# A change to a kernel

A Trainium2 kernel in Tile. Each change is traced through the code before it is run; then its result is given, and at the end why.

## The inputs

From the reference program:

~~~python
D_MODEL = 1024
BATCH = 1
SEQ = 512
DEPTH = 2
MEM_TOKENS = 256
N_BRANCH = 4
BRANCH_DIM = 512
CONV_DIM = 512
CONV_WIDTH = 3
DSA_HEADS = 8
DSA_HEAD_DIM = 64
IDX_HEADS = 8
IDX_DIM = 64
TOPK_MAX = 256
Q_BLOCK = 128
HG_HEADS = 4
HG_DK = 128
HG_DV = 128
HG_CHUNK = 64
MEM_HEADS = 4
MEM_HEAD_DIM = 128
ROPE_THETA = 500000.0
ROT_DIM = DSA_HEAD_DIM // 4
FFN_DIM = ((8 * D_MODEL // 3 + 255) // 256) * 256
EPS = 1e-6
SPLIT_SIZES = (CONV_DIM, CONV_DIM, CONV_DIM,
               DSA_HEADS * DSA_HEAD_DIM, DSA_HEAD_DIM, DSA_HEAD_DIM,
               IDX_HEADS * IDX_DIM, IDX_DIM, IDX_HEADS,
               HG_HEADS * HG_DK, HG_HEADS * HG_DK, HG_HEADS * HG_DV, HG_HEADS * HG_DV,
               MEM_HEADS * MEM_HEAD_DIM,
               N_BRANCH * D_MODEL)
IN_COLS = sum(SPLIT_SIZES)
kernel_name = 'hybrid_gated_conv_dsa_hgrn2_mem'
_drawn_inputs = setup_inputs
def setup_inputs(seed: int = 0) -> dict:
    key = jax.random.key(seed)
    ks = jax.random.split(key, 20)
    f32 = jnp.float32
    def nrm(k, shape, scale):
        return jax.random.normal(k, shape, f32) * scale
    def gain(k, shape):
        return 1.0 + 0.02 * jax.random.normal(k, shape, f32)
    return {
        'x': nrm(ks[0], (BATCH, SEQ, D_MODEL), 1.0),
        'mem': nrm(ks[1], (BATCH, MEM_TOKENS, D_MODEL), 1.0),
        'positions': jnp.broadcast_to(jnp.arange(SEQ, dtype=jnp.int32), (BATCH, SEQ)),
        'norm_mix': gain(ks[2], (DEPTH, D_MODEL)),
        'w_in': nrm(ks[3], (DEPTH, D_MODEL, IN_COLS), D_MODEL ** -0.5),
        'conv_w': nrm(ks[4], (DEPTH, CONV_WIDTH, CONV_DIM), CONV_WIDTH ** -0.5),
        'dsa_q_norm': gain(ks[5], (DEPTH, DSA_HEAD_DIM)),
        'dsa_k_norm': gain(ks[6], (DEPTH, DSA_HEAD_DIM)),
        'hgrn_lower_bounds': nrm(ks[7], (DEPTH, HG_HEADS * HG_DK), 0.5),
        'hgrn_out_norm': gain(ks[8], (DEPTH, HG_DV)),
        'mem_norm': gain(ks[9], (D_MODEL,)),
        'mem_w_kv': nrm(ks[10], (DEPTH, D_MODEL, 2 * MEM_HEADS * MEM_HEAD_DIM), D_MODEL ** -0.5),
        'mem_q_norm': gain(ks[11], (DEPTH, MEM_HEAD_DIM)),
        'mem_k_norm': gain(ks[12], (DEPTH, MEM_HEAD_DIM)),
        'w_lift': nrm(ks[13], (DEPTH, N_BRANCH, BRANCH_DIM, D_MODEL), BRANCH_DIM ** -0.5),
        'w_out': nrm(ks[14], (DEPTH, D_MODEL, D_MODEL), D_MODEL ** -0.5),
        'norm_ffn': gain(ks[15], (DEPTH, D_MODEL)),
        'ffn_w_up': nrm(ks[16], (DEPTH, D_MODEL, 2 * FFN_DIM), D_MODEL ** -0.5),
        'ffn_w_down': nrm(ks[17], (DEPTH, FFN_DIM, D_MODEL), FFN_DIM ** -0.5),
    }
def setup_inputs(seed=0):
    import zlib
    import numpy as np
    out = dict(_drawn_inputs(seed))
    spreads = {}
    factors = {'dsa_q_norm': 8.0,
     'dsa_k_norm': 8.0,
     'hgrn_lower_bounds': 4.192,
     'hgrn_out_norm': 5.98,
     'mem_norm': 8.0,
     'mem_q_norm': 8.0,
     'mem_k_norm': 8.0,
     'norm_ffn': 2.704}
    for name, (base, spread) in spreads.items():
        noise = np.random.default_rng([zlib.crc32(name.encode()), seed]).standard_normal(out[name].shape)
        drawn = base * np.exp(spread * noise) if base else spread * noise
        out[name] = __import__('jax').numpy.asarray(drawn.astype(out[name].dtype))
    for name, factor in factors.items():
        out[name] = (out[name] * factor).astype(out[name].dtype)
    return out
~~~

## The kernel

This version passes the check below. Parts that the changes do not touch are left out, as marked.

~~~python
import math
from contextlib import ExitStack
from itertools import chain, cycle
import numpy as np
import concourse.bass as bass
import concourse.tile as tile
from concourse import mybir
from concourse.masks import make_identity
from concourse._compat import with_exitstack
F32 = mybir.dt.float32
F32R = mybir.dt.float32r
I32 = mybir.dt.int32
# ... lines 13 to 17 left out
P = 128
S = 512
NT = S // P
D = 1024
KD = D // P
DEPTH = 2
MEM = 256
HD = 64
ROT = 16
# ... lines 27 to 37 left out
AHEAD = 3000
# ... lines 39 to 41 left out
AT_BUFS = 2
# ... lines 43 to 46 left out
W_BUFS, RAW_BUFS, G_BUFS, PT_BUFS, PR_BUFS = 4, 3, 4, 2, 5
# ... lines 48 to 60 left out
def hybrid_trunk(ctx: ExitStack, tc: tile.TileContext, x, mem, positions, norm_mix, w_in, conv_w,
# ... lines 62 to 65 left out
    consts = ctx.enter_context(tc.tile_pool(name="consts", bufs=1))
    start = ctx.enter_context(ExitStack())
    state = ctx.enter_context(tc.tile_pool(name="state", bufs=1))
    wpool = ctx.enter_context(tc.tile_pool(name="weights", bufs=2))
    psx = ctx.enter_context(ExitStack())
    bank = {}
    def mixer_banks():
        psx.close()
        pm = psx.enter_context(tc.tile_pool(name="pmm", bufs=MM_BUFS, space=PSUM, reuse_waits="tile"))
        pa = psx.enter_context(tc.tile_pool(name="pat", bufs=2, space=PSUM, reuse_waits="tile"))
        bank.update(mm=lambda: pm.tile([P, 512], F32, name="mm"),
                    at=lambda: pa.tile([P, 512], F32, name="at", bufs=AT_BUFS),
# ... lines 78 to 86 left out
    sp = start.enter_context(tc.tile_pool(name="start", bufs=1))
# ... lines 88 to 92 left out
    def A(dst, src, func, **kw):
        names = tables.get(func, ())
        name = table["set"] if table["set"] in names else next(iter(names), None)
        if name is not None and name != table["set"]:
            load = act.preload_act_table_set(name)
            for u in table["users"]:
                tc.add_manual_dep(load.ins, u.name, order, reason="table set")
            table.update(set=name, load=load.ins, users=[])
        i = act.activation(dst, src, func, **kw)
        if name is not None:
            tc.add_manual_dep(i.ins, table["load"].name, order, reason="table set")
            table["users"].append(i.ins)
        return i
    def mm_ps():
        return bank["mm"]()
    def at_ps():
        return bank["at"]()
# ... lines 110 to 114 left out
    ident = consts.tile([P, P], F32, name="ident")
    make_identity(nc, ident)
    ones_d = consts.tile([P, P], F32, name="ones_d")
    dve.memset(ones_d, 1.0 / D)
# ... lines 119 to 126 left out
    neg = consts.tile([P, 1], F32, name="neg")
    dve.memset(neg, NONC)
    causal_bias = consts.tile([P, P], F32, name="causal_bias")
    dve.memset(causal_bias, 0.0)
    pool.affine_select(causal_bias, causal_bias, pattern=[[-1, P]], compare_op=OP.is_ge, fill=OFF,
                       base=0, channel_multiplier=1)
    future = consts.tile([P, P], U8, name="future")
    dve.tensor_scalar(future, causal_bias, 0.0, None, op0=OP.is_lt)
    tri_f = sp.tile([P, P], F32, name="tri_f")
    dve.memset(tri_f, 1.0)
    pool.affine_select(tri_f, tri_f, pattern=[[1, P]], compare_op=OP.is_ge, fill=0.0, base=0,
                       channel_multiplier=-1)
    tri = consts.tile([P, P], U8, name="tri")
    dve.tensor_copy(tri, tri_f)
    ps = tr_ps()
    for _ in range(WARM):
        pe.matmul(ps[:, :P], ones_d, ones_d, start=True, stop=True)
    rows_m = sp.tile([KD, P], F32, name="rows_m")
    rows = sp.tile([P, P], F32, name="rows")
    n_rows = 70
# ... lines 147 to 155 stand in the diff
                    (32, conv_w.rearrange("l w (c p) -> (l w c) p", p=P)),
                    (56, hgrn_lower_bounds.rearrange("l (c p) -> (l c) p", p=P)),
                    (64, hgrn_out_norm), (66, mem_q_norm), (68, mem_k_norm)):
        (nc.scalar if lo < 56 else nc.gpsimd).dma_start(rows[lo:lo + src.shape[0], :], src)
    prm_m = consts.tile([P, KD], F32, name="prm_m")
    prm = consts.tile([P, n_rows], F32, name="prm")
    first = {}
    def parameters(dst, src, n):
        ps = at_ps()
        pe.transpose(ps[:, :n], src[:n, :], ident[:n, :n])
        return A(dst, ps[:, :n], AF.Copy)
    def behind(i, *names):
        for n in names:
            tc.add_manual_dep(i.ins, first[n].ins.name, order, reason="first work")
    def g_mix(l, c):
        return prm[:, l * KD + c:l * KD + c + 1]
    def g_ffn(l, c):
        return prm[:, 16 + l * KD + c:16 + l * KD + c + 1]
    def g_mem(c):
        return prm_m[:, c:c + 1]
    def g_conv(l, w, c):
        i = 32 + (l * 3 + w) * 4 + c
        return prm[:, i:i + 1]
    def col(i):
        return prm[:, i:i + 1]
    gq_b, gk_b = [], []
    for l in range(DEPTH):
        a = sp.tile([P, HD], F32, name=f"gq_raw{l}")
        nc.gpsimd.dma_start(a, bass.AP(tensor=dsa_q_norm.tensor, offset=dsa_q_norm.offset + l * HD,
# ... lines 185 to 189 left out
        nc.gpsimd.dma_start(b, bass.AP(tensor=dsa_k_norm.tensor, offset=dsa_k_norm.offset + l * HD,
                                       ap=[[0, P], [1, HD]]))
        gk_b.append(b)
    def rstd(dst, ms, y, a):
        A(y, ms, AF.Ln, bias=eps[:, 0:1])
        A(y, y, AF.Exp, scale=-0.5, bias=half[:, 0:1])
        i = A(a, y, AF.Square, scale=2.0)
        dve.scalar_tensor_tensor(a, ms, EPS, a, op0=OP.add, op1=OP.mult)
        dve.scalar_tensor_tensor(dst, a, 3.0, y, op0=OP.subtract, op1=OP.mult, reverse0=True)
        return i
    def rstd_into(dst, ms, scratch, n):
        rstd(dst, ms, scratch(n), scratch(n))
    def small(n, name="small", bufs=12):
        return consts.tile([P, 8], F32, name=name, bufs=bufs)[:, :n]
    def sigmoid(dst, z, e):
        A(e, z, AF.Abs)
        A(e, e, AF.Exp, scale=-1.0)
        A(e, e, AF.Ln, bias=one[:, 0:1])
        dve.scalar_tensor_tensor(e, z, 0.0, e, op0=OP.min, op1=OP.subtract)
        A(dst, e, AF.Exp)
    class Chunk:
        def __init__(self, src, kt, n):
            self.kt, self.step = kt, min(kt, 1024 // n)
            raw = wpool.tile([P, 2048], F32, name="w_raw", bufs=RAW_BUFS)[:, :kt * n].rearrange("p (k n) -> p k n", n=n)
            halves = first.get("n", 0) < 2
            first["n"] = first.get("n", 0) + 1
# ... lines 216 to 221 stand in the diff
            self.parts = []
            for k in range(0, kt, self.step):
                e = min(kt, k + self.step)
                m = (e - k) * n
# ... lines 226 to 232 stand in the diff
        def at(self, k):
            hi, lo = self.parts[k // self.step][1:]
            return hi[:, k % self.step, :], lo[:, k % self.step, :]
        def tile(self, k, j):
            hi, lo = self.at(k)
            return hi[:, j * P:(j + 1) * P], lo[:, j * P:(j + 1) * P]
    def wchunk(src, kt, n):
        return Chunk(src, kt, n)
    def pair(a, k, s=slice(None)):
        return a[0][:, k, s], a[1][:, k, s]
    def features(w, a, js, k0=0, kt=None, pss=None):
        kt = w.kt if kt is None else kt
        pss = [mm_ps() for _ in js] if pss is None else pss
        for ks, _, _ in w.parts:
            for j, ps in zip(js, pss):
                for k in ks:
                    mm3(ps, w.tile(k, j), pair(a, k0 + k), k0 + k == 0, k0 + k == kt - 1)
        return pss
    def tokens(w, a, t, ps, k0=0, kt=None):
        kt = w.kt if kt is None else kt
        for k in range(k0, k0 + w.kt):
            mm3(ps, pair(a, k, slice(t * P, (t + 1) * P)), w.at(k - k0), k == 0, k == kt - 1)
    def mm3(ps, a, b, first, last, go_on=False):
        ah, al = a
# ... lines 257 to 263 stand in the diff
        return (state.tile([P, KD, S], F32R, name="h_hi", bufs=1),
                state.tile([P, KD, S], F32R, name="h_lo", bufs=1))
    def h_chunk(h, ssq, c, gain, xs):
        A(h[0][:, c, :], xs, AF.Copy, scale=gain)
        dve.scalar_tensor_tensor(h[1][:, c, :], xs, gain, f(h[0][:, c, :]), op0=OP.mult, op1=OP.subtract)
        if ssq is not None:
            square(ssq, c, xs)
    def like(a, b):
        return a.rearrange("p (a b) -> p a b", b=P) if len(b.shape) > len(a.shape) else a
    def square(ssq, c, xs):
        if c == 0:
            A(ssq, xs, AF.Square)
        else:
            sq = state.tile([P, S], F32, name="sq", bufs=2)
            A(like(sq, xs), xs, AF.Square)
            dve.tensor_add(ssq, ssq, sq)
    def new_ssq():
        return state.tile([P, S], F32, name="ssq", bufs=1)
    def scratch512(n):
        return state.tile([P, S], F32, name="sq", bufs=2)[:, :n]
    def norm_feature(ssq):
        ps = tr_ps()
        pe.matmul(ps, ones_d, ssq, start=True, stop=True)
# ... lines 287 to 290 left out
        ps = tr_ps()
# ... lines 292 to 296 left out
    def steps(*gens):
        gens = list(gens)
        while gens:
            for g in list(gens):
                if next(g, gens) is gens:
                    gens.remove(g)
# ... lines 303 to 306 left out
    def rope_tables():
# ... lines 308 to 310 left out
        ps = tr_ps()
        pe.transpose(ps[:, :NT], pos_f, ident[:NT, :NT])
# ... lines 313 to 322 left out
        def nearest(dst, src, scale):
            dve.tensor_scalar(dst, src, scale, None, op0=OP.mult)
            dve.tensor_scalar(dst, dst, 1.5 * 2.0 ** 23, None, op0=OP.add)
            dve.tensor_scalar(dst, dst, -1.5 * 2.0 ** 23, None, op0=OP.add)
        n, q, qa, y2, sn, cs, t1 = (tt(f"rope{i}") for i in range(7))
# ... lines 328 to 333 left out
        dve.scalar_tensor_tensor(qa, q, -1.0, q, op0=OP.mult, op1=OP.max)
        dve.tensor_mul(y2, r, r)
        for dst, top in ((sn, 9), (cs, 10)):
            dve.tensor_scalar(dst, y2, -1.0 / (top * (top - 1)), 1.0, op0=OP.mult, op1=OP.add)
            for k in range(top - 2, 1, -2):
                dve.tensor_mul(dst, dst, y2)
                dve.tensor_scalar(dst, dst, -1.0 / (k * (k - 1)), 1.0, op0=OP.mult, op1=OP.add)
        dve.tensor_mul(sn, sn, r)
        dve.tensor_scalar(n, qa, -1.0, 2.0, op0=OP.mult, op1=OP.add)
        dve.tensor_mul(q, q, n)
        dve.tensor_scalar(qa, qa, -1.0, 1.0, op0=OP.mult, op1=OP.add)
        for d, u, v, op in ((sin2, sn, cs, OP.add), (cos2, cs, sn, OP.subtract)):
            dve.tensor_mul(y2, u, qa)
            dve.tensor_mul(t1, v, q)
            dve.tensor_tensor(y2, y2, t1, op=op)
            for hf in range(2):
                dve.tensor_copy(d[:, :, hf * 8:hf * 8 + 8], y2.rearrange("p (a b) -> p a b", b=ROT // 2))
    h = new_h()
    mem_ss = small(2, name="mem_ss", bufs=1)
    mem_r = small(2, name="mem_r", bufs=1)
# ... lines 354 to 382 stand in the diff
        yield
        xin = sp.tile([P, NT, D], F32, name="xin")
        for hf in range(2):
            behind(nc.sync.dma_start(xin[:, 2 * hf:2 * hf + 2, :],
                                     x[0, hf * 2 * P:(hf + 1) * 2 * P, :].rearrange("(t p) d -> p t d", p=P)), "load")
            if hf == 0:
                yield
        xs = small(NT, "xs", 1)
# ... lines 391 to 397 stand in the diff
            ps = tr_ps()
            for t in range(NT):
                pe.transpose(ps[:, t * P:(t + 1) * P], xin[:, t, c * P:(c + 1) * P], ident)
            A(xc[:, c, :], ps, AF.Copy)
            h_chunk(h, None, c, g_mix(0, c), xc[:, c, :])
            if c % 2:
                nc.scalar.dma_start(x_dram[:, c - 1:c + 1, :], xc[:, c - 1:c + 1, :])
        yield
        ps = tr_ps()
        for t in range(NT):
            diag = sp.tile([P, P], F32, name="diag", bufs=2)
            dve.tensor_scalar(diag, ident, r_t[:, t:t + 1], float(P), op0=OP.mult, op1=OP.mult)
            pe.matmul(ps[:, t * P:(t + 1) * P], ones_h, diag, start=True, stop=True)
        A(r_b, ps, AF.Copy)
        norms.extend((r_t, r_b))
    def mem_kv(l):
        kv = sp.tile([P, 4, 2, 2, MEM], F32R, name="kv", bufs=1)
        for half in range(2):
            pss = [mm_ps() for _ in range(2)]
            for k0 in (0, 4):
                w = wchunk(mem_w_kv[l][k0 * P:(k0 + 4) * P, half * 512:(half + 1) * 512], 4, 512)
# ... lines 419 to 426 stand in the diff
                for t in range(2):
                    ps = pss[t].rearrange("p (h d) -> p h d", d=P)
                    hi, lo = (kv[:, :, 1, e, t * P:(t + 1) * P] for e in range(2))
                    with tc.high_priority(offset=AHEAD):
                        A(hi, ps, AF.Copy, scale=mem_r[:, t:t + 1])
                        dve.scalar_tensor_tensor(lo, ps, mem_r[:, t:t + 1], f(hi), op0=OP.mult, op1=OP.subtract)
            else:
                kus = [sp.tile([P, 4, P], F32, name="ku", bufs=2) for _ in range(2)]
                ms, r = small(8), small(8, "mk_r", 2)
                for t, ku in enumerate(kus):
                    with tc.high_priority(offset=AHEAD):
                        A(ku.rearrange("p a b -> p (a b)"), pss[t], AF.Copy)
                for t, ku in enumerate(kus):
                    sq = scratch512(S).rearrange("p (a b) -> p a b", b=P)
                    A(sq, ku, AF.Square, scale=P ** -0.5)
                    dve.tensor_reduce(ms[:, 4 * t:4 * t + 4], sq, axis=AX.X, op=OP.add)
                dve.tensor_mul(ms, ms, mem_r2)
                rstd_into(r, ms, small, 8)
                dve.tensor_mul(r, r, mem_r8)
                for t, ku in enumerate(kus):
                    dve.tensor_mul(ku, ku, r[:, 4 * t:4 * t + 4, None].to_broadcast([P, 4, P]))
                for q in range(2):
                    ps = tr_ps()
                    for j in range(2):
                        for t in range(2):
                            pe.transpose(ps[:, (2 * j + t) * P:(2 * j + t + 1) * P], kus[t][:, 2 * q + j, :], ident)
                    ps = ps.rearrange("p (a b) -> p a b", b=MEM)
                    hi, lo = (kv[:, 2 * q:2 * q + 2, 0, e, :] for e in range(2))
                    A(hi, ps, AF.Copy, scale=col(68 + l))
# ... lines 456 to 463 stand in the diff
    nllb = consts.tile([P, H4], F32, name="nllb")
    inv = consts.tile([P, H4], F32, name="inv")
    a0, a1 = prm[:, 56:60], prm[:, 60:64]
    mx, e0, e1, sm, z0 = (small(H4, name=f"lb{i}", bufs=1) for i in range(5))
    dve.tensor_max(mx, a0, a1)
    dve.tensor_sub(e0, a0, mx)
    dve.tensor_sub(e1, a1, mx)
    A(e0, e0, AF.Exp)
    A(e1, e1, AF.Exp)
    dve.tensor_add(sm, e0, e1)
    dve.reciprocal(sm, sm)
    dve.tensor_mul(e0, e0, sm)
    dve.tensor_mul(e1, e1, sm)
    dve.tensor_add(e1, e0, e1)
    dve.tensor_sub(e1, e1, e0)
    dve.tensor_scalar(mx, e1, 2.0 ** -60, None, op0=OP.max)
    A(mx, mx, AF.Ln)
    dve.tensor_scalar(z0, e1, 0.0, OFF, op0=OP.is_le, op1=OP.mult)
    dve.tensor_add(llb, mx, z0)
# ... lines 483 to 486 left out
    def mixer(l, h, norms, cm, cf):
# ... lines 488 to 498 left out
        def after(i, n, m):
            if n == 2 and m == 0:
                for j in (i.ins, table["load"]):
                    tc.add_manual_dep(j, marks["y"].ins.name, order, reason="recurrence's end first")
        def lift(n, y, merged, last=None):
            def gates(m):
                gw = wchunk(w_in[l][:, C_GATE + n * D + m * P:C_GATE + n * D + (m + 2) * P], KD, 256)
                gs = [gate_tile()[:, :S] for _ in range(2)]
                for g, ps in zip(gs, features(gw, h, (0, 1))):
                    with tc.high_priority(offset=AHEAD):
# ... lines 509 to 511 left out
                    else:
                        after(A(g, g, AF.Tanh, scale=0.5), n, m)
# ... lines 514 to 516 left out
            for m in range(0, KD, 2):
                if look:
                    gs, ahead = ahead, gates(m + 2) if m + 2 < KD else None
# ... lines 520 to 523 left out
                for i in range(2):
                    g, pl = gs[i], pls[i]
                    with tc.high_priority(offset=AHEAD):
# ... lines 527 to 533 left out
                    if last is not None:
                        last(m + i)
                yield
# ... lines 537 to 544 left out
        def script(steps, gens):
            for c in steps:
# ... lines 547 to 557 left out
        def conv_branch(y):
            for c2 in range(2):
                us = [gate_tile(), gate_tile()]
                w = wchunk(w_in[l][:, C_AX + c2 * 256:C_AX + (c2 + 1) * 256], KD, 256)
                for u, ps in zip(us, features(w, h, (0, 1))):
                    pool.memset(u[:, 0:2], 0.0)
                    with tc.high_priority(offset=AHEAD):
                        dve.tensor_mul(u[:, 2:], ps, r_b)
                yield
                w = wchunk(w_in[l][:, C_AC + c2 * 256:C_AC + (c2 + 1) * 256], KD, 256)
                for j, ps in enumerate(features(w, h, (0, 1))):
                    c, u = 2 * c2 + j, us[j]
                    v = gate_tile()[:, :S]
                    with tc.high_priority(offset=AHEAD):
                        dve.tensor_mul(v, ps, r_b)
                    dve.tensor_mul(u[:, 2:], u[:, 2:], v)
                    A(v, u[:, 0:S], AF.Copy, scale=g_conv(l, 0, c))
# ... lines 575 to 577 left out
                yield
                w = wchunk(w_in[l][:, C_AB + c2 * 256:C_AB + (c2 + 1) * 256], KD, 256)
                for j, ps in enumerate(features(w, h, (0, 1))):
                    c, u = 2 * c2 + j, us[j][:, 2:]
                    with tc.high_priority(offset=AHEAD):
                        dve.tensor_mul(u, u, ps)
                    A(y[0][:, c, :], u, AF.Copy)
                    dve.tensor_sub(y[1][:, c, :], u, f(y[0][:, c, :]))
                yield
        def mem_branch(mp, y_m):
            r2 = small(NT, "r2", 1)
            dve.tensor_mul(r2, r_t, r_t)
            for q in range(2):
                w = wchunk(w_in[l][:, C_MQ + q * 256:C_MQ + (q + 1) * 256], KD, 256)
                kvs = []
                for j in range(2):
                    k = mp.tile([P, 2, MEM], F32R, name="mk", bufs=2)
# ... lines 595 to 597 left out
                for j, pq in enumerate(features(w, h, (0, 1))):
# ... lines 599 to 601 left out
                    with tc.high_priority(offset=AHEAD):
                        A(qh, pq, AF.Copy, scale=col(66 + l))
                        A(sq, pq, AF.Square)
# ... lines 605 to 614 left out
                yield
                for j in range(2):
                    hh, rs, k = 2 * q + j, rss[j], kvs[j]
                    v = mp.tile([P, 2, MEM], F32R, name="mv", bufs=MV_BUFS)
                    nc.sync.dma_start(f(v), kv_dram[l][:, hh, 1])
                    for hf in range(2):
                        ps = at_ps()
                        for i in range(2):
                            s = slice((2 * hf + i) * P, (2 * hf + i + 1) * P)
                            mm3(ps[:, i * MEM:(i + 1) * MEM], (qgs[j][0][:, s], qgs[j][1][:, s]),
                                (k[:, 0, :], k[:, 1, :]), True, True)
                        mx, sm = small(2), small(2)
                        dve.tensor_reduce(mx, ps.rearrange("p (a b) -> p a b", b=MEM), axis=AX.X, op=OP.max,
                                          negate=True)
                        dve.tensor_mul(mx, mx, rs[:, 2 * hf:2 * hf + 2])
                        prs = []
                        for i in range(2):
                            p = mp.tile([P, MEM], F32, name="mprob", bufs=MP_BUFS)
                            A(p, ps[:, i * MEM:(i + 1) * MEM], AF.Exp, bias=mx[:, i:i + 1],
                              scale=rs[:, 2 * hf + i:2 * hf + i + 1], accum_out=sm[:, i:i + 1])
# ... lines 635 to 637 left out
                        for i, p in enumerate(prs):
                            dve.tensor_scalar(p, p, sm[:, i:i + 1], None, op0=OP.mult)
                            for b in range(2):
                                pe.transpose(pp[:, (2 * b + i) * P:(2 * b + i + 1) * P], p[:, b * P:(b + 1) * P], ident)
                        ph, pl = (mp.tile([P, 2, 2 * P], F32R, name=nm, bufs=1) for nm in ("mpt_hi", "mpt_lo"))
                        pp = pp.rearrange("p (a b) -> p a b", b=2 * P)
                        A(ph, pp, AF.Copy)
                        dve.tensor_sub(pl, pp, f(ph))
                        py = at_ps()[:, :2 * P]
                        for b in range(2):
                            d = slice(b * P, (b + 1) * P)
                            mm3(py, (v[:, 0, d], v[:, 1, d]), (ph[:, b, :], pl[:, b, :]), b == 0, b == 1)
                        d = slice(hf * 2 * P, (hf + 1) * 2 * P)
                        A(y_m[0][:, hh, d], py, AF.Copy)
                        dve.tensor_sub(y_m[1][:, hh, d], py, f(y_m[0][:, hh, d]))
                        yield
        def values(hv):
            ws = [wchunk(w_in[l][k0 * P:(k0 + 4) * P, C_GI:C_GI + 512], 4, 512) for k0 in (0, 4)]
            for t in range(NT):
                ps = mm_ps()
                for k in range(KD):
                    mm3(ps, pair(h, k, slice(t * P, (t + 1) * P)), ws[k // 4].at(k % 4), k == 0, k == KD - 1)
                A(hv[:, t, :], ps, AF.Copy, scale=r_t[:, t:t + 1])
            yield
        with pool_("dsa") as dp:
# ... lines 663 to 667 left out
            def dots(ps, q, k, hh, t, n):
                s = slice(t * P, (t + 1) * P)
                pe.matmul(ps, q[:, hh, s], k[0][:, :n], start=True, stop=False)
                pe.matmul(ps, q[:, hh, s], k[1][:, :n], start=False, stop=True)
            def attend(t, dp2, y_b):
                n = (t + 1) * P
                s = slice(t * P, (t + 1) * P)
                for q in range(2):
                    probs = []
                    for i in range(4):
# ... lines 678 to 681 left out
                        dve.tensor_tensor_reduce(out=p, in0=ps, in1=biases[t], scale=-1.0, scalar=-OFF * 4,
                                                 op0=OP.add, op1=OP.min, accum_out=mx)
                        A(p, p, AF.Exp, bias=mx, scale=-1.0, accum_out=sm)
                        dve.reciprocal(sm, sm)
                        A(p, p, AF.Copy, scale=sm)
                        probs.append(p)
                    pt = dp2.tile([P, NT, S], F32, name="pt", bufs=PT_BUFS)
                    for b in range(t + 1):
                        pp = tr_ps()
                        for e in range(2):
                            for i in range(2):
                                pe.transpose(pp[:, (2 * e + i) * P:(2 * e + i + 1) * P],
                                             probs[2 * i + e][:, b * P:(b + 1) * P], ident)
                        A(pt[:, b, :], pp, AF.Copy)
# ... lines 696 to 701 left out
                    hi, lo = (y_b[x][:, 2 * q:2 * q + 2, s] for x in range(2))
                    A(hi, pv, AF.Copy)
                    dve.tensor_sub(lo, pv, f(hi))
                    yield
            with pool_("idx") as ip:
# ... lines 707 to 710 left out
                def rope(u, heads, t):
# ... lines 712 to 718 left out
                    hf = ROT // 2
                    dve.tensor_sub(v[:, :, 0:hf], a[:, :, 0:hf], b[:, :, hf:])
                    dve.tensor_add(v[:, :, hf:], a[:, :, hf:], b[:, :, 0:hf])
                def headnorm(u, heads, gain):
                    sq = ip.tile([P, 4, HD], F32, name="hn_sq", bufs=1)[:, :heads]
                    A(sq, u, AF.Square, scale=HD ** -0.5)
# ... lines 725 to 730 left out
                def heads_T(dst, h0, u, heads, t):
                    ps = tr_ps()[:, :heads * HD]
                    for i in range(heads // 2):
                        pe.transpose(ps[:, i * P:(i + 1) * P], u[:, i * P:(i + 1) * P], ident)
                    ps = ps.rearrange("p (a b) -> p a b", b=P)
                    s = slice(t * P, (t + 1) * P)
                    for e in range(2):
                        d = dst[:, h0 + e:h0 + heads:2, s]
                        src = ps[e * HD:(e + 1) * HD]
                        A(d[0:HD], src, AF.Copy)
                        dve.tensor_sub(d[HD:P], src, f(d[0:HD]))
                def unit(ps, t, c0, heads):
                    u = ip.tile([P, 4, HD], F32, name="unit", bufs=3)[:, :heads]
                    A(u.rearrange("p a b -> p (a b)"), ps[:, c0:c0 + heads * HD], AF.Copy, scale=r_t[:, t:t + 1])
                    return u
                def twin(ps, t, c0, norm, dst):
                    u = ip.tile([P, 2, HD], F32, name="twin", bufs=2)
                    A(u[:, 0, :], ps[:, c0:c0 + HD], AF.Copy, scale=r_t[:, t:t + 1])
# ... lines 749 to 753 left out
                    pe.transpose(ps, u.rearrange("p a b -> p (a b)"), ident)
                    s = slice(t * P, (t + 1) * P)
                    A(dst[0][:, s], ps, AF.Copy)
# ... lines 757 to 761 left out
                def c_kv(ps, t):
                    A(vt[:, t, :], ps[:, 64:128], AF.Copy, scale=r_t[:, t:t + 1])
# ... lines 764 to 767 left out
                def c_last(ps, t):
                    A(iw[:, t, :], ps[:, 192:200], AF.Copy, scale=r8_t[:, t:t + 1])
# ... lines 770 to 778 left out
                def select(t):
                    n = (t + 1) * P
                    score = ip.tile([P, S], F32, name="score", bufs=1)[:, :n]
                    for hh in range(8):
# ... lines 783 to 785 left out
                        A(rel, ps, AF.Relu, scale=HD ** -0.5)
# ... lines 787 to 792 left out
                    yield
                    for i in range(TOPK // 8):
# ... lines 795 to 797 left out
                        if i % 4 == 3:
                            yield
                    dve.tensor_scalar(biases[t], score, REPL, OFF, op0=OP.not_equal, op1=OP.mult)
                def projections():
                    for c0, n, handle in ((C_DK, 256, c_kv), (C_DK + 256, 256, c_iq), (C_DK + 512, 200, c_last),
                                          (C_DQ, 256, c_q(0)), (C_DQ + 256, 256, c_q(1))):
                        w = wchunk(w_in[l][:, c0:c0 + n], KD, n)
# ... lines 805 to 808 left out
                        yield
                y_m, y_a = new_y(mix2), new_y(mix)
                mix.tile([P, SPACER_R], F32, name="spacer_r")
                with pool_("memat", "left") as mp:
                    sel = chain(select(1), select(2), select(3))
                    script(EARLY[l], {"b": projections(), "c": conv_branch(y_a), "m": mem_branch(mp, y_m), "s": sel})
                mgp = cf.enter_context(pool_("mgp", "left"))
                merged = mgp.tile([P, KD, S], F32, name="merged")
# ... lines 817 to 820 left out
            with pool_("att", "left") as dp2:
                weave(chain(lift(0, y_a, merged), values(hv)), chain(*(attend(t, dp2, y_b) for t in range(NT))), R2)
        with pool_("hgrn") as hp:
# ... lines 824 to 840 left out
            def logits():
                for q in range(2):
                    for nm, base in (("zf", C_GF), ("zq", C_GQ), ("zg", C_GG)):
                        w = wchunk(w_in[l][:, base + q * 256:base + (q + 1) * 256], KD, 256)
                        for j, ps in enumerate(features(w, h, (0, 1))):
                            z = zs[nm, 2 * q + j] = tmp(nm, 2)
                            with tc.high_priority(offset=AHEAD):
                                dve.tensor_mul(z, ps, r_b)
                        yield
            def head(hh):
# ... lines 851 to 853 left out
                A(e, e, AF.Exp, scale=-1.0)
                c = slice(hh, hh + 1)
                if l == 0:
                    A(e, e, AF.Ln, bias=one[:, 0:1])
                else:
                    A(e, e, AF.Ln, scale=inv[:, c], bias=inv[:, c])
                dve.scalar_tensor_tensor(ls, z, 0.0, e, op0=OP.min, op1=OP.subtract)
                dve.tensor_sub(z, ls, z)
                if l:
                    A(e, ls, AF.Abs, bias=nllb[:, c])
                    A(e, e, AF.Exp, scale=-1.0)
# ... lines 865 to 898 left out
                yield
                pa = at_ps()
                for t in range(NT):
                    s = slice(t * P, (t + 1) * P)
# ... lines 903 to 909 left out
                for t in range(NT - 1):
                    pe.transpose(pk[:, t * P:(t + 1) * P], ks[:, t * P:(t + 1) * P], ident)
                kst = hp.tile([P, NT - 1, P], F32, name="kst")
                A(kst, pk[:, :(NT - 1) * P].rearrange("p (a b) -> p a b", b=P), AF.Copy)
# ... lines 914 to 918 left out
                for t in range(NT - 1):
                    u = pu[:, t * P:(t + 1) * P]
                    if t == 0:
                        A(st[:, 0, :], u, AF.Copy)
# ... lines 923 to 926 left out
                for t in range(NT):
                    s = slice(t * P, (t + 1) * P)
# ... lines 929 to 935 left out
                A(osq, po, AF.Square)
                pm = tr_ps()
                if hh < 3:
                    oh, ol = (hp.tile([P, S], F32R, name=nm) for nm in ("osq_hi", "osq_lo"))
                    A(oh, osq, AF.Copy)
# ... lines 941 to 949 left out
                A(y_c[0][:, hh, :], y, AF.Copy)
                dve.tensor_sub(y_c[1][:, hh, :], y, f(y_c[0][:, hh, :]))
                yield
            script(HG[l], {"z": logits(), "H": chain(*(head(hh) for hh in range(4))), "l": lift(1, y_b, merged)})
# ... lines 954 to 957 left out
        sx = (res.tile([P, KD // 2, 768], F32R, name="s_hi"), res.tile([P, KD // 2, 768], F32R, name="s_lo"))
        if last_layer:
            xr = res.tile([P, NT, D], F32, name="x_tok")
        else:
            xr = res.tile([P, KD, S], F32, name="xT")
            for c in range(KD):
                nc.sync.dma_start(xr[:, c, :], x_dram[:, c, :])
        with pool_("outp") as op:
            mg = (op.tile([P, KD, S], F32R, name="mg_hi"), op.tile([P, KD, S], F32R, name="mg_lo"))
            xcs = {}
            def x_at(m):
                if not last_layer:
                    return xr[:, m, :]
                if m not in xcs:
                    xcs[m] = op.tile([P, S], F32, name="xc", bufs=3) if m < KD - 1 else xr[:, :, m * P:(m + 1) * P]
                    nc.sync.dma_start(xcs[m], like(x_dram[:, m, :], xcs[m]))
                return xcs[m]
            def last(m):
                A(mg[0][:, m, :], merged[:, m, :], AF.Copy, scale=0.5)
                dve.scalar_tensor_tensor(mg[1][:, m, :], merged[:, m, :], 0.5, f(mg[0][:, m, :]),
                                         op0=OP.mult, op1=OP.subtract)
            run(lift(2, y_c, merged, last))
            h2 = new_h()
            ssq2 = new_ssq()
            def turned(m):
                ps = tr_ps()
                ps3 = ps.rearrange("p (a b) -> p a b", b=P)
                for t in range(NT):
                    pe.transpose(ps[:, t * P:(t + 1) * P], like(x_at(m), ps3)[:, t], ident)
                A(xr[:, :, m * P:(m + 1) * P], ps3, AF.Copy)
            def forms(m):
                square(ssq2, m, x_at(m))
                if last_layer and m < KD - 1:
                    turned(m)
# ... lines 992 to 996 left out
                a, b = slice(0, S // 2), slice(S // 2, S)
                A(u, x_at(c), AF.Copy, scale=g_ffn(l, c))
                A(like(v, x_at(m)), x_at(m), AF.Copy, scale=g_ffn(l, m))
# ... lines 1000 to 1003 left out
                for dst, n, src in ((h2, slice(c, c + 1), u), (h2, slice(m, m + 1), v)):
                    A(dst[0][:, n, :], src[:, None, :], AF.Copy)
                    dve.tensor_sub(dst[1][:, n, :], src[:, None, :], f(dst[0][:, n, :]))
                for s, src in ((slice(0, S), w), (slice(S, S + S // 2), z)):
                    A(sx[0][:, k, s], src, AF.Copy)
                    dve.tensor_sub(sx[1][:, k, s], src, f(sx[0][:, k, s]))
            residual(x_at, w_out[l], mg, KD, 256, None, None, None, done=forms)
        return h2, sx, ssq2, xr, merged, (lambda: turned(KD - 1)) if last_layer else (lambda: None)
    def residual(x_at, w2d, a, kt, cols, h2, ssq2, gain, spill=False, done=None):
        for m0 in range(0, KD, cols // P):
            ws = []
            k0 = 0
            per = 2048 // cols
            while k0 < kt:
                n = min(per, kt - k0)
                ws.append((k0, n, wchunk(w2d[k0 * P:(k0 + n) * P, m0 * P:m0 * P + cols], n, cols)))
                k0 += n
            pss = [mm_ps() for _ in range(cols // P)]
            for js in ([range(cols // P)] if m0 + cols // P < KD else [[j] for j in range(cols // P)]):
                for k0, n, w in ws:
                    features(w, a, js, k0, kt, [pss[j] for j in js])
            for j in range(cols // P):
                m = m0 + j
                xm = x_at(m)
                dve.tensor_add(xm, xm, like(pss[j], xm))
# ... lines 1029 to 1034 left out
    def down_tokens(x_tok, w2d, a, kt, store):
        for c0 in range(0, D, 512):
            cols = slice(c0, c0 + 512)
            pss = [mm_ps() for _ in range(NT)]
            for k0 in range(0, kt, 4):
                n = min(4, kt - k0)
                w = wchunk(w2d[k0 * P:(k0 + n) * P, cols], n, 512)
                for ks, _, _ in w.parts:
                    for t in range(NT):
                        for k in ks:
                            mm3(pss[t], pair(a, k0 + k, slice(t * P, (t + 1) * P)), w.at(k),
                                k0 + k == 0, k0 + k == kt - 1)
            for t in range(NT):
                dve.tensor_add(x_tok[:, t, cols], x_tok[:, t, cols], pss[t])
                if store:
                    nc.sync.dma_start(out[0][t * P:(t + 1) * P, cols], x_tok[:, t, cols])
    class Block:
        def __init__(self, raw, n):
            self.raw, self.n = raw, n
            self.parts = []
        def rows(self, src, odd, i):
            return src.rearrange("(k e p) n -> p k e n", e=2, p=P)[:, 2 * i:2 * i + 2, odd, :]
        def load(self, src, odd):
            self.moves = [nc.sync.dma_start(self.raw[:, 2 * i:2 * i + 2, :], self.rows(src, odd, i)) for i in range(2)]
            return self
        def add(self, src, odd, behind=(), how=None):
            for i in range(2):
                m = nc.gpsimd.dma_start(self.raw[:, 2 * i:2 * i + 2, :], self.rows(src, odd, i), accum_op=OP.add)
                for b in behind:
# ... lines 1064 to 1066 left out
        def plus(self, other):
            for i in range(2):
                with tc.high_priority(offset=AHEAD):
                    k = slice(2 * i, 2 * i + 2)
                    dve.tensor_add(self.raw[:, k, :], self.raw[:, k, :], other.raw[:, k, :])
        def split(self, act_behind=(), dve_behind=()):
            parts = []
            for i in range(2):
                hi, lo = (wpool.tile([P, 1024], F32R, name=nm, bufs=W_BUFS)[:, :2 * self.n].rearrange("p (k n) -> p k n", n=self.n)
                          for nm in ("w_hi", "w_lo"))
                with tc.high_priority(offset=AHEAD):
                    for i, others in ((A(hi, self.raw[:, 2 * i:2 * i + 2, :], AF.Copy), act_behind),
                                      (dve.tensor_sub(lo, self.raw[:, 2 * i:2 * i + 2, :], f(hi)), dve_behind)):
                        for o in others:
                            tc.add_manual_dep(i.ins, o.ins.name, order, reason="product that comes first")
                parts.append((hi, lo))
            return parts
    def ffn(l, h, sx, ssq, xr, spare, late):
        last = l == DEPTH - 1
# ... lines 1086 to 1092 left out
        with tc.tile_pool(name="ffn", bufs=1) as fp:
# ... lines 1094 to 1105 left out
            def product(pss, form, parts, first, mid=None):
                src, odd, s0 = form
                n = parts[0][0].shape[2]
                for i, (hi, lo) in enumerate(parts):
                    for t in range(2):
                        for k in range(2):
                            kk = 2 * i + k
                            c = kk if odd is None else 2 * kk + odd
                            mm3(pss[t][:, :n], pair(src, c, slice(s0 + t * P, s0 + (t + 1) * P)),
                                (hi[:, k, :], lo[:, k, :]), first and kk == 0, kk == 3, not first)
                    if i == 0 and mid is not None:
                        mid()
            def turn(tiles, t0, q):
                n = widths[q]
                base = 4 * (q % 3)
                for t, src in enumerate(tiles):
                    ps = tr_ps()
                    for i in range(n // P):
                        pe.transpose(ps[:, i * P:(i + 1) * P], src[:, i * P:(i + 1) * P], ident)
                    ps = ps[:, :n].rearrange("p (a b) -> p a b", b=P)
                    hi, lo = (x[:, base:base + n // P, (t0 + t) * P:(t0 + t + 1) * P] for x in a)
                    A(hi, ps, AF.Copy)
                    dve.tensor_sub(lo, ps, f(hi))
# ... lines 1129 to 1143 left out
            def p5(q):
                d = st[q]
                d["C"] = accs("C")
                product(d["C"], S1, d["X"].split(*zip(*st[q - 1]["g"]) if q else ()), True)
            def p1(q, mid=None):
# ... lines 1149 to 1151 left out
                product(d["A"], A11, w.split(), True, mid)
            def p6(q):
# ... lines 1154 to 1157 left out
                product(d["B"], S2, d["X"].split(), True)
            def p3(q):
                d = st[q]
                product(d["C"], S4, d["Y"].split(), False)
                d["Y"].add(up_w(q), 0)
            def p2(q):
                d = st[q]
                w = block(widths[q], "w_raw" if q else "f_raw").load(gate_w(q), 1)
                product(d["A"], A12, w.split(), False)
                d["X"].plus(w)
            def p7(q):
                product(st[q]["B"], S3, st[q]["Y"].split(), False)
            def p4(q):
# ... lines 1171 to 1173 left out
                product(d["BC"[q == Q - 1]], A22, d["X"].split(), q == Q - 1)
            def silu_mul(dst, src, t, other):
                return (A(dst, src, AF.Silu, scale=norm["r"][:, t:t + 1]),
                        dve.scalar_tensor_tensor(dst, other, norm["n"][:, t:t + 1], dst, op0=OP.mult, op1=OP.mult))
            pending = []
            def flush():
                for args in pending:
                    turn(*args)
                pending.clear()
            def hi_prio():
                return tc.high_priority(offset=AHEAD)
            def down(q):
# ... lines 1186 to 1190 left out
                if last:
# ... lines 1192 to 1203 left out
            for q in range(Q):
# ... lines 1205 to 1215 left out
                with hi_prio():
                    for t in range(2):
                        A(d1[t], d["A"][t][:, :n], AF.Copy)
# ... lines 1219 to 1229 left out
                turn(g, 0, q)
# ... lines 1231 to 1243 left out
    for l in range(DEPTH):
        with ExitStack() as ctx_ffn:
            with ExitStack() as ctx_mix:
                hf, sx, ssq, xr, spare, late = mixer(l, h, (lambda: (norm_token(ssq), norm_feature(ssq))) if l else (lambda: norms),
                                        ctx_mix, ctx_ffn)
            ffn_banks()
            h, ssq = ffn(l, hf, sx, ssq, xr, spare, late)
# ... lines 1251 to 1256 left out
def kernel(**inputs):
# ... lines 1258 to 1260 left out
    from concourse import mybir as _mybir
    from concourse.bass_utils import run_bass_kernel_spmd as _run
# ... lines 1263 to 1276 left out
~~~

## The check

Each version is built for the chip and then run in the instruction-level simulator with its race detector on. The run must end, and the outputs must be finite and agree with the reference within bounds. A version can fail by a data race, a semaphore race, a deadlock, NaN or inf, wrong values, a read of memory that it has not written, or a refusal by the build. The simulator fills memory that was never written with NaN and refuses most reads of bytes that still belong to an earlier tile. Tile gives a tile its slot at its first write; tiles of one tag take their slots in the order in which the code first writes them, while other ready work may be reordered; a deadlock over slots is found when the kernel is built.

## Change 1, to the kernel above

~~~diff
--- before.py
+++ after.py
@@ -147,9 +147,10 @@
     warm = consts.tile([P, 1], F32, name="warm")
     A(warm, one, AF.Exp)
     mem_in = sp.tile([P, 2, D], F32, name="mem_in")
-    for hf in range(2):
+    def load_mem(hf):
         cs = slice(hf * D // 2, (hf + 1) * D // 2)
         nc.sync.dma_start(mem_in[:, :, cs], mem[0][:, cs].rearrange("(t p) d -> p t d", p=P))
+    load_mem(0)
     nc.scalar.dma_start(rows_m, mem_norm.rearrange("(c p) -> c p", p=P))
     for lo, src in ((0, norm_mix.rearrange("l (c p) -> (l c) p", p=P)),
                     (16, norm_ffn.rearrange("l (c p) -> (l c) p", p=P)),
@@ -216,6 +217,8 @@
             for k in ((0, kt // 2) if halves else (0,)):
                 e = k + kt // 2 if halves else kt
                 first["load"] = nc.sync.dma_start(raw[:, k:e], src[k * P:e * P].rearrange("(k p) n -> p k n", p=P))
+                if first["n"] == 1 and k == 0:
+                    load_mem(1)
                 first.setdefault("landing", []).append(first["load"])
                 if first["n"] == 3:
                     tc.add_manual_dep(first["load"].ins, first["landing"][1].ins.name, landed, reason="more urgent transfer")
@@ -226,7 +229,7 @@
                 hi, lo = (wpool.tile([P, 1024], F32R, name=nm, bufs=W_BUFS)[:, :m].rearrange("p (k n) -> p k n", n=n)
                           for nm in ("w_hi", "w_lo"))
                 with tc.high_priority(offset=AHEAD):
-                    behind(A(hi, raw[:, k:e], AF.Copy), "mt" if "w" in first else "mt3" if k else "prm")
+                    behind(A(hi, raw[:, k:e], AF.Copy), f"mt{min(7, 4 * first['n'] - 3 + k)}")
                     dve.tensor_sub(lo, raw[:, k:e], f(hi))
                 self.parts.append((range(k, e), hi, lo))
             first["w"] = True
@@ -257,7 +260,7 @@
         bh, bl = b
         pe.matmul(ps, ah, bh, start=first, stop=False, skip_group_check=go_on)
         pe.matmul(ps, ah, bl, start=False, stop=False, skip_group_check=go_on)
-        pe.matmul(ps, al, bh, start=False, stop=last, skip_group_check=go_on)
+        return pe.matmul(ps, al, bh, start=False, stop=last, skip_group_check=go_on)
     x_dram = nc.dram_tensor("x_spill", [P, KD, S], F32, kind="Internal").ap()
     kv_dram = [nc.dram_tensor(f"kv{l}", [P, 4, 2, 2, MEM], F32, kind="Internal").ap() for l in range(DEPTH)]
     def new_h():
@@ -354,29 +357,36 @@
     mem_sq = sp.tile([P, D], F32, name="mem_sq")
     mt = (sp.tile([P, KD, MEM], F32R, name="mt_hi"), sp.tile([P, KD, MEM], F32R, name="mt_lo"))
     mem_r2, mem_r8 = small(8, name="mem_r2", bufs=1), small(8, name="mem_r8", bufs=1)
-    def mem_in_T():
-        def turned(c):
+    def mem_in_T(cs):
+        for c in cs:
             ps = tr_ps()
             for t in range(2):
-                first["turn"] = pe.transpose(ps[:, t * P:(t + 1) * P], mem_in[:, t, c * P:(c + 1) * P], ident)
-            return ps
-        first["prm"] = parameters(prm_m, rows_m, KD)
-        for c in range(KD):
-            ps = turned(c)
-            first["mt" if c > 3 else "mt3"] = A(mt[0][:, c, :], ps[:, :MEM], AF.Copy, scale=g_mem(c))
+                turn = pe.transpose(ps[:, t * P:(t + 1) * P], mem_in[:, t, c * P:(c + 1) * P], ident)
+                if c == 4:
+                    behind(turn, "product")
+            if c < 2:
+                first["turn"] = turn
+            first[f"mt{c}"] = A(mt[0][:, c, :], ps[:, :MEM], AF.Copy, scale=g_mem(c))
             dve.scalar_tensor_tensor(mt[1][:, c, :], ps[:, :MEM], g_mem(c), f(mt[0][:, c, :]),
                                      op0=OP.mult, op1=OP.subtract)
+    def mem_begin():
+        first["prm"] = parameters(prm_m, rows_m, KD)
+        mem_in_T(range(KD // 2))
         ps = at_ps()
         for _ in range(FILL):
             behind(pe.matmul(ps[:, :P], ones_d, ones_d, start=True, stop=True), "turn")
+    def mem_rest():
+        with tc.high_priority(offset=AHEAD):
+            mem_in_T(range(KD // 2, KD))
         for t in range(2):
-            behind(A(mem_sq, mem_in[:, t, :], AF.Square, scale=D ** -0.5, accum_out=mem_ss[:, t:t + 1]), "mt")
+            behind(A(mem_sq, mem_in[:, t, :], AF.Square, scale=D ** -0.5, accum_out=mem_ss[:, t:t + 1]), "mt7")
         rstd_into(mem_r, mem_ss, small, 2)
         dve.tensor_copy(mem_r8.rearrange("p (a b) -> p a b", b=4), mem_r[:, :, None].to_broadcast([P, 2, 4]))
         dve.tensor_mul(mem_r2, mem_r8, mem_r8)
+        yield from ()
     norms = []
     def first_h():
-        parameters(prm, rows, n_rows)
+        behind(parameters(prm, rows, n_rows), "mt7")
         yield
         rope_tables()
         yield
@@ -391,7 +401,7 @@
         r_t = small(NT, "rstd_t", 2)
         r_b = state.tile([P, S], F32, name="rstd", bufs=1)
         for t in range(NT):
-            behind(A(mem_sq, xin[:, t, :], AF.Square, scale=D ** -0.5, accum_out=xs[:, t:t + 1]), "mt")
+            behind(A(mem_sq, xin[:, t, :], AF.Square, scale=D ** -0.5, accum_out=xs[:, t:t + 1]), "mt7")
         rstd_into(r_t, xs, small, NT)
         xc = sp.tile([P, KD, S], F32, name="xc")
         for c in range(KD):
@@ -419,8 +429,9 @@
                 for ks, _, _ in w.parts:
                     for t in range(2):
                         for k in ks:
-                            mm3(pss[t], pair(mt, k0 + k, slice(t * P, (t + 1) * P)), w.at(k),
-                                k0 + k == 0, k0 + k == KD - 1)
+                            first.setdefault("product", mm3(
+                                pss[t], pair(mt, k0 + k, slice(t * P, (t + 1) * P)), w.at(k),
+                                k0 + k == 0, k0 + k == KD - 1))
                 if k0 == 0:
                     yield
             if half:
@@ -456,8 +467,8 @@
                     dve.scalar_tensor_tensor(lo, ps, col(68 + l), f(hi), op0=OP.mult, op1=OP.subtract)
             nc.scalar.dma_start(kv_dram[l][:, :, half], f(kv[:, :, half]))
             yield
-    mem_in_T()
-    steps(chain(mem_kv(0), mem_kv(1)), first_h())
+    mem_begin()
+    steps(chain(mem_kv(0), mem_kv(1)), chain(mem_rest(), first_h()))
     start.close()
     H4 = 4
     llb = consts.tile([P, H4], F32, name="llb")
~~~

### Trace

1. Hunks in order:
   - The `mem_in` loads become `load_mem(hf)`, with only `load_mem(0)` issued at that point.
   - `Chunk.__init__` issues `load_mem(1)` after its first raw transfer, when `first["n"] == 1 and k == 0`.
   - The chunk's `hi` copy follows a computed key `mt{min(7, 4*n-3+k)}` instead of `mt`, `mt3` or `prm`.
   - `mm3` returns its last matmul.
   - `mem_in_T` is split into `mem_begin` (c 0..3, FILL) and `mem_rest` (c 4..7, squares, rstd). It touches `tr` and `at` PSUM tiles, `mt`, `mem_sq`, `mem_ss`, `mem_r`, `mem_r2` and `mem_r8`.
   - The copy into `prm` follows `mt7`, and so do the `xin` squares.
   - `mem_kv` records `first["product"]`.
   - The driver becomes `mem_begin()` and then `steps(..., chain(mem_rest(), first_h()))`.

2. Halves of `mem_in`. `load_mem(0)` writes columns 0..511 for both t. `load_mem(1)` writes 512..1023. `mem_begin` transposes c = 0..3, and c = 3 reads `mem_in[:, t, 384:512]`, so it stays in the first half. c = 4 reads 512:640, from the second half. Does any read of the second half come earlier in the code than its write? The write is traced when the first Chunk is built, so the generator order has to be run.

3. Order of `steps`. Trip 1, generator one: `mem_kv(0)`, half 0, k0 = 0. `wchunk(..., 4, 512)` gives kt = 4 and step = min(4, 2) = 2. `halves` is taken before the increment (0 < 2, true), then `first["n"]` becomes 1. The load loop runs k = 0 and k = 2. At k = 0 `load_mem(1)` is traced, and at k = 2 it is not. Products for k 0..3 follow, then `yield`.
   Trip 1, generator two: `mem_rest` runs in full, since `yield from ()` makes it a generator but yields nothing. `chain` then enters `first_h`, which copies `prm` and yields.
   So transposes of c 4..7 and the squares over all of `mem_in[:, t, :]` are traced after both loads, and the generated waits cover them. The never-written-bytes question closes on `load_mem(1)` preceding the first `mem_kv` yield.

4. Could `load_mem(1)` be issued twice or never? `first["n"]` equals 1 only during the first Chunk, whose loop has k == 0 exactly once. Every printed call to `wchunk` before `steps` is inside a function not yet called. It is issued once.

5. Keys of `behind`. The lookup `first[n].ins.name` happens while tracing, so a missing key would raise an error.
   - Chunk 1: k = 0 gives min(7, 1) = `mt1`, and k = 2 gives `mt3`. Both are set by `mem_begin`.
   - Chunk 2 (n = 2): k = 0 gives `mt5`, and k = 2 gives `mt7`. It is built on trip 2 of generator one, after `mem_rest` set mt4..mt7.
   - Chunk 3 and later: 4*3-3 = 9, clipped to `mt7`.
   - A much later chunk gives `mt7` again. With kt = 8 and n = 256 the step is 4, which also clips.
   - `"product"` is set in trip 1 before c == 4 asks for it. `"turn"` is set at c = 0 and 1 before FILL asks.
   No printed line still asks for `mt`. Whether an omitted line does cannot be seen.

6. `setdefault("product", mm3(...))` evaluates `mm3` on every trip, so all 3 matmuls per k and t are still emitted and the first result is kept. The order is t outer, k inner, as before. The flags are unchanged: start at k0 + k == 0 and stop at 7. The kept instruction is the third matmul of t = 0, k = 0. `pe.matmul` results already serve `behind` in the FILL loop, so the returned object has `.ins`.

7. Do the new ordering edges need semaphores they lack? Chunk `hi` copy after `mtN` is ScalarE after ScalarE. Transpose c = 4 after `product` is TensorE after TensorE. `prm` copy and squares after `mt7` are ScalarE both. FILL after `turn` is TensorE both. None carries a data dependency: the data reads of `mt`, `raw` and `prm` are tracked separately. These edges only shape order.

8. Is there a cycle? c = 4 transpose → product of chunk 1 → `w_hi`/`w_lo` of chunk 1 → raw transfer, plus `mt1` and `mt3` → c ≤ 3 transposes → `load_mem(0)` and `prm_m`. The product needs `mt` slice 0 only. Nothing in that chain needs c ≥ 4, `prm` or `mem_rest`. Every added edge points to an instruction earlier in the code.

9. Slots. The `tr` tiles are each written and read within their own c step, so c = 4 waiting for the product holds back later `tr` tiles. Those are the rest of `mem_rest`, then `rope_tables`, then the k half in trip 2.
   Might `tr_ps` share the `mm` slots (its definition is left out)? Then the two `pss` tiles precede c = 4's tile. Both are first written from chunk 1 alone. The old form already held `pss` across the yield while `first_h` and `rope_tables` used `tr_ps`, and between the same points the c 4..7 tiles now come and go, each freed by its two readers `mt[0]` and `mt[1]`. They do not wait on the open `pss`' completion.
   `at` has 2 slots: `prm_m`, then FILL, then `prm`. The third waits for the `prm_m` copy or the FILL matmuls, both already due earlier. The `prm` copy waits for `mt7`, and no `at` tile lies between.

10. Weight slots. `w_hi` and `w_lo` have 4 each. Chunk 1 takes 2 and chunk 2 takes 2. Chunk 2's copies wait for `mt5` and `mt7`, which of the products need only the first. `w_raw` has 3 slots. Chunk 3's edge to `landing[1]` still means chunk 1's second transfer, because `load_mem` does not append to `landing`. The `xin` edges on `"load"` use `first["load"]`, which `load_mem` leaves alone.

11. PSUM. Could transposes for c 4..7 disturb the open accumulation in `pss`? The Trainium skill's page on PSUM says a first matmul clears written-bits over its bank and quadrants, and a transpose is such a write. `pss[0]`, `pss[1]` and the `tr` tile are separate tiles of 512 fp32 columns, one bank each, all live. They are therefore in different banks, and the bits of the open groups stand.

12. Readers of the moved values. `mem_r2` and `mem_r8` are first read in trip 2's k branch, and `mem_r` in half 1. `mem_rest` writes them in trip 1. `col(68 + l)` reads `prm`, written in trip 1 by `first_h`. `mem_sq` is written by the mem squares, then the `xin` squares, in that code order. The small tiles of `rstd_into` precede those of the k branch, as before. The `g_mem` scale reads `prm_m`, written at the head of `mem_begin`.

13. Activation tables. Each load waits for users traced before it, and later users wait for it. The table edges of `Ln` and `Exp` in `mem_rest` also point backward. Under `high_priority` only copies and vector operations move earlier, and no yield lies inside that block.

14. Weighing. The arithmetic is the same, and each key exists when asked for. The riskiest access is the c = 4..7 transposes of the late half of `mem_in`. It closes because `load_mem(1)` is traced in the first Chunk, before `mem_rest` first runs. The remaining risk is an omitted line using an old key, or a slot arrangement not printed. The forecast is a pass.

Verdict before the run: it passes the check (chance of passing: 91 in 100).

### Result

The version passed the check. It also gave the right result on a Trainium2 chip.

## Why change 1 passed

A near version read memory that it had not written, or went out of bounds:

~~~text
RuntimeError: Attempt to read data for sbuf tensor prm_129 (id: 22) accessed memory that's uninitialized
~~~

From that version to this one:

~~~diff
--- before.py
+++ after.py
@@ -387,6 +387,6 @@
     norms = []
     def first_h():
+        behind(parameters(prm, rows, n_rows), "mt7")
         yield
-        parameters(prm, rows, n_rows)
         rope_tables()
         yield
~~~

The place most easily broken is the first write of `prm`. `steps` advances the two generators in turn, and code order decides what a read finds. In trip 1 `mem_kv(0)` stops at its `if k0 == 0: yield`; then `mem_rest` runs through, because `yield from ()` yields nothing, and `first_h` starts. Here `behind(parameters(prm, rows, n_rows), "mt7")` stands before `first_h`'s first `yield`, so `prm` is written in trip 1. In trip 2 `mem_kv(0)` resumes first and its k branch reads `col(68 + l)`, a column of `prm`.

The near version has `yield` before `parameters(prm, rows, n_rows)`. Its write then comes in trip 2, after `mem_kv(0)` has been advanced, so the k branch reads unwritten bytes. The message names `prm_129` as uninitialized; it names no reader, but the k branch's reads of `col(68 + l)` are the only reads of `prm` in the printed code traced before that write.

The new edge to `mt7` only orders: `mem_rest` has set that key in the same trip. The second half of `mem_in` is likewise safe, as `load_mem(1)` is issued inside the first Chunk, before `mem_rest` is entered. The rule comes from the code's generator order and the message: a write must precede its first read in the order traced.

The trace in hindsight. The forecast was right; step 12 decided it with "written in trip 1 by `first_h`", resting on step 3. Step 8 is false in "plus `mt1` and `mt3`": the recorded product uses part 0, whose copy follows `mt1` alone. Step 9 is false in "`rope_tables`, then the k half in trip 2": the k half comes first. Its "held `pss` across the yield while `first_h` and `rope_tables` used `tr_ps`" is false for `rope_tables`, which is traced in trip 2 after half 0's `pss` were finished. It is also false for `first_h` in trip 1, which used only `at_ps` there; only in trip 5 does `first_h` use `tr_ps` beside the open `pss` of `mem_kv(1)`. Step 12 is false in where `mem_r8` and `mem_r` are first read: `mem_rest` itself reads `mem_r` to fill `mem_r8`, and `mem_r8` to form `mem_r2`, each after its write. Step 13 is false in "only copies and vector operations": `pe.transpose` is inside that block too. Steps 5, 9 and 11 leaned on left-out lines; the pass settles the doubts over old keys and slots, and the chip run gave the right result.

To carry over. When work is moved between interleaved generators, list which side of each `yield` every first write and first read stands on, and run the trips by hand, since moving a write past one `yield` can put it behind a reader in the other generator.
